# A change to a kernel

A Trainium2 kernel in Tile. Each change is traced through the code before it is run; then its result is given, and at the end why.

## The inputs

From the reference program:

~~~python
D_MODEL = 2048
BATCH = 1
SEQ = 512
DEPTH = 1
HEAD_DIM = 128
ROPE_THETA = 10000.0
BLOCK = 128
A_PATTERNS = ((128, 1), (512, 4), (2048, 16))
A_HEADS_PER_GROUP = 4
A_GROUPS = len(A_PATTERNS)
A_HEADS = A_HEADS_PER_GROUP * A_GROUPS
A_QKV = A_HEADS * HEAD_DIM
A_OUT = A_HEADS_PER_GROUP * HEAD_DIM
B_Q_HEADS = 8
B_KV_HEADS = 2
B_GROUP = B_Q_HEADS // B_KV_HEADS
B_WINDOW = 128
B_Q = B_Q_HEADS * HEAD_DIM
B_KV = B_KV_HEADS * HEAD_DIM
IN_COLS = 3 * A_QKV + B_Q + 2 * B_KV + 2 * D_MODEL
PEER_HEADS = 8
PEER_QDIM = 256
PEER_HALF = PEER_QDIM // 2
N_KEYS = 128
N_EXPERTS = N_KEYS * N_KEYS
PEER_TOPK = 16
PEER_CHUNK = 128
PLE_DIM = 256
LN_EPS = 1e-5
DN_ALPHA = (2 * DEPTH) ** 0.25
DN_BETA = (8 * DEPTH) ** -0.25
kernel_name = "hybrid_dilated_swa_peer_deepnorm"
_drawn_inputs = setup_inputs
def setup_inputs(seed: int = 0) -> dict:
    key = jax.random.key(seed)
    ks = jax.random.split(key, 18)
    f = jnp.float32
    def nrm(k, shape, scale):
        return jax.random.normal(k, shape, f) * scale
    return {
        "x": nrm(ks[0], (BATCH, SEQ, D_MODEL), 1.0),
        "p": nrm(ks[1], (DEPTH, BATCH, SEQ, PLE_DIM), 1.0),
        "w_in": nrm(ks[2], (DEPTH, D_MODEL, IN_COLS), D_MODEL ** -0.5),
        "sinks": nrm(ks[3], (DEPTH, B_Q_HEADS), 0.5),
        "w_branch_a": nrm(ks[4], (DEPTH, A_OUT, D_MODEL), A_OUT ** -0.5),
        "w_branch_b": nrm(ks[5], (DEPTH, B_Q, D_MODEL), B_Q ** -0.5),
        "w_out": nrm(ks[6], (DEPTH, D_MODEL, D_MODEL), DN_BETA * D_MODEL ** -0.5),
        "ln1_g": 1.0 + nrm(ks[7], (DEPTH, D_MODEL), 0.02),
        "ln1_b": nrm(ks[8], (DEPTH, D_MODEL), 0.02),
        "peer_wq": nrm(ks[9], (DEPTH, D_MODEL, PEER_HEADS * PEER_QDIM), D_MODEL ** -0.5),
        "peer_subkeys": nrm(ks[10], (DEPTH, PEER_HEADS, 2, N_KEYS, PEER_HALF), PEER_HALF ** -0.5),
        "peer_u": nrm(ks[11], (DEPTH, N_EXPERTS, D_MODEL), D_MODEL ** -0.5),
        "peer_v": nrm(ks[12], (DEPTH, N_EXPERTS, D_MODEL), DN_BETA * PEER_HEADS ** -0.5),
        "ple_gate": nrm(ks[13], (DEPTH, D_MODEL, D_MODEL), D_MODEL ** -0.5),
        "ple_proj": nrm(ks[14], (DEPTH, PLE_DIM, D_MODEL), DN_BETA * PLE_DIM ** -0.5),
        "ln2_g": 1.0 + nrm(ks[15], (DEPTH, D_MODEL), 0.02),
        "ln2_b": nrm(ks[16], (DEPTH, D_MODEL), 0.02),
    }
def setup_inputs(seed=0):
    import zlib
    import numpy as np
    out = dict(_drawn_inputs(seed))
    spreads = {}
    factors = {'sinks': 8.0, 'ln2_g': 2.748, 'ln2_b': 2.901}
    for name, (base, spread) in spreads.items():
        noise = np.random.default_rng([zlib.crc32(name.encode()), seed]).standard_normal(out[name].shape)
        drawn = base * np.exp(spread * noise) if base else spread * noise
        out[name] = __import__('jax').numpy.asarray(drawn.astype(out[name].dtype))
    for name, factor in factors.items():
        out[name] = (out[name] * factor).astype(out[name].dtype)
    return out
~~~

## The kernel

This version passes the check below. Parts that the changes do not touch are left out, as marked.

~~~python
import math
from contextlib import ExitStack
import concourse.bass as bass
import concourse.tile as tile
from concourse import mybir
from concourse.masks import make_identity
from concourse._compat import with_exitstack
F32 = mybir.dt.float32
F32R = mybir.dt.float32r
BF16 = mybir.dt.bfloat16
U32 = mybir.dt.uint32
AF = mybir.ActivationFunctionType
ALU = mybir.AluOpType
AX = mybir.AxisListType
PSUM = bass.MemoryType.PSUM
DRAM = bass.MemoryType.DRAM
P = 128
T = 512
# ... lines 19 to 26 stand in the diff
NEG = -3.0e38
GE = 8
HK = 128
@with_exitstack
def hybrid_layer(
    ctx: ExitStack,
    tc: tile.TileContext,
    xT: bass.AP,
    x: bass.AP,
    pT: bass.AP,
    w_z: bass.AP,
    w_v: bass.AP,
    rope: bass.AP,
    masks: bass.AP,
    sinks: bass.AP,
    w_br: bass.AP,
    w_out: bass.AP,
    ln1c: bass.AP,
    ln1: bass.AP,
    w_q: bass.AP,
    subk: bass.AP,
    iota: bass.AP,
    u_dense: bass.AP,
    u_rows: bass.AP,
    v_dense: bass.AP,
    v_rows: bass.AP,
    w_gate: bass.AP,
    w_proj: bass.AP,
    ln2: bass.AP,
    out: bass.AP,
):
    nc = tc.nc
    gp = ctx.enter_context(tc.tile_pool(name="gp", bufs=1))
    wp = ctx.enter_context(tc.tile_pool(name="wp", bufs=3))
    pp = ctx.enter_context(tc.tile_pool(name="pp", bufs=8, space=PSUM))
    dp = ctx.enter_context(tc.tile_pool(name="dp", bufs=1, space=DRAM))
    ident = gp.tile([P, P], F32, name="ident")
    make_identity(nc, ident)
    x_rows = x.rearrange("(n r) d -> r n d", r=NT)
    out_rows = out.rearrange("(n r) d -> r n d", r=NT)
    def bank(name, dt=F32):
        return pp.tile([P, 512], dt, tag="ps", name=name)
    last_lo = [None]
    def load_split(src, name, n=1024, eng=None):
        raw = wp.tile([P, 1024], F32, tag="raw", name=f"raw_{name}")
        nc.sync.dma_start(raw[:, :n], src)
        hi = wp.tile([P, 1024], F32R, tag="whi", name=f"whi_{name}")
        lo = wp.tile([P, 1024], F32R, tag="wlo", name=f"wlo_{name}")
        nc.scalar.activation(hi[:, :n], raw[:, :n], AF.Copy)
        last_lo[0] = (eng or nc.vector).tensor_sub(lo[:, :n], raw[:, :n], hi[:, :n])
        return hi, lo
    def mm3(ps, whi, wlo, mhi, mlo, start, stop, **kw):
        nc.tensor.matmul(ps, whi, mhi, start=start, stop=False, **kw)
        nc.tensor.matmul(ps, whi, mlo, start=False, stop=False, **kw)
        nc.tensor.matmul(ps, wlo, mhi, start=False, stop=stop, **kw)
    def slots(name):
# ... lines 83 to 97 stand in the diff
    wf = {}
    for u in range(KB // 2):
        raw = wp.tile([P, 1024], F32, tag="raw", name=f"raw_x{u}")
        nc.sync.dma_start(raw, xT[:, u * 1024:(u + 1) * 1024])
        if u % 4 == 0:
            for i in range(2):
                wf[i] = load_split(w_z[i][:, u * 256:u * 256 + 1024], f"first{i}_{u}")
        rv = raw.rearrange("p (k t) -> p k t", t=T)
        ks = slice(2 * u, 2 * u + 2)
        nc.scalar.activation(xs[0][:, ks, :], rv, AF.Copy)
        nc.vector.tensor_sub(xs[1][:, ks, :], rv, xs[0][:, ks, :])
        for i in range(2):
            hi, lo = wf[i]
            for kb in (2 * u, 2 * u + 1):
                s = slice((kb % 8) * P, (kb % 8 + 1) * P)
                mm3(first[i], hi[:, s], lo[:, s], xs[0][:, kb, :], xs[1][:, kb, :], kb == 0, kb == KB - 1)
    s1 = ctx.enter_context(ExitStack())
    op = s1.enter_context(tc.tile_pool(name="op", bufs=1))
    tp = s1.enter_context(tc.tile_pool(name="tp", bufs=17))
    sp = s1.enter_context(tc.tile_pool(name="sp", bufs=3))
    o_hi = op.tile([P, 12, T], F32R, name="o_hi")
    o_lo = op.tile([P, 12, T], F32R, name="o_lo")
    def t2k(name, dt=F32):
        return tp.tile([P, T], dt, tag="t2k", name=name)
    sa = ExitStack()
    ap_ = sa.enter_context(tc.tile_pool(name="ap", bufs=1))
    vp = sa.enter_context(tc.tile_pool(name="vp", bufs=2))
    rope_t = ap_.tile([P, 2, T], F32, name="rope_t")
# ... lines 126 to 137 left out
    def roped(cb, name, nat):
        ps = first[cb] if cb < 2 else column_block(w_z[cb], xs, name)
# ... lines 140 to 150 left out
    def transposed(blocks, name):
        ps = bank(f"pt_{name}")
        for i, b in enumerate(blocks):
            nc.tensor.transpose(ps[:, i * P:(i + 1) * P], b, ident)
        n = len(blocks) * P
        o = t2k(f"t_{name}")
        nc.scalar.activation(o[:, :n], ps[:, :n], AF.Copy)
        return o
    def store_o(ps, i, nat):
        hi, lo = o_hi[:, i, :], o_lo[:, i, :]
        if nat:
            hi, lo, src = natural(hi), natural(lo), natural_out(ps)
        else:
            src = ps
        nc.scalar.activation(hi, src, AF.Copy)
        nc.vector.tensor_sub(lo, src, hi)
    def score_max(o, s, mask, m):
        nc.vector.tensor_tensor_reduce(
            out=o, in0=s, in1=mask, scale=1.0, scalar=NEG, op0=ALU.add, op1=ALU.max, accum_out=m)
# ... lines 170 to 173 left out
    def a_v(j):
        vps = [bank(f"vps{j}_{tb}") for tb in range(NT)]
        for u in range(KB // 2):
            hi, lo = load_split(w_v[j][:, u * 768:(u + 1) * 768], f"v{j}_{u}", 768)
            for k in range(2):
                kb = 2 * u + k
                s = slice(k * 384, (k + 1) * 384)
                for tb in range(NT):
                    ts = slice(tb * P, (tb + 1) * P)
                    mm3(vps[tb][:, :384], xs[0][:, kb, ts], xs[1][:, kb, ts], hi[:, s], lo[:, s],
                        kb == 0, kb == KB - 1)
        v = vp.tile([P, NT, 384], F32, tag="v", name=f"v{j}")
        for tb in range(NT):
            nc.scalar.activation(v[:, tb, :], vps[tb][:, :384], AF.Copy)
        return v
    def a_scores(j, qk):
# ... lines 190 to 193 left out
        for r in range(NT):
            ps = bank(f"s{j}0{r}")
# ... lines 196 to 198 left out
            p0.append(o)
        for g in (1, 2):
            q, k = qk[g]
            ps = bank(f"s{j}{g}")
            o = t2k(f"p{j}{g}")
            for r in range(NT):
                c = slice(r * P, (r + 1) * P)
                nc.tensor.matmul(ps[:, c], q[:, c], k[:, c], start=True, stop=True)
            for r in range(NT):
                c = slice(r * P, (r + 1) * P)
                score_max(o[:, c], ps[:, c], m_g[g], m[:, g, r:r + 1])
            pr.append(o)
# ... lines 211 to 215 left out
        for r in range(NT):
            c = slice(r * P, (r + 1) * P)
            nc.scalar.activation(p0[r], p0[r], AF.Exp, bias=nm[:, r:r + 1], scale=SC,
                                 accum_out=l[:, 0, r:r + 1])
            for g in (1, 2):
                nc.scalar.activation(pr[g - 1][:, c], pr[g - 1][:, c], AF.Exp, bias=nm[:, r:r + 1],
                                     scale=SC, accum_out=l[:, g, r:r + 1])
# ... lines 223 to 226 left out
        for r in range(NT):
            c = slice(r * P, (r + 1) * P)
# ... lines 229 to 232 left out
    def a_out(j, v, p0, pr):
        po = bank(f"o{j}")
        for rk in range(NT):
            c = slice(rk * P, (rk + 1) * P)
            pt = transposed([p0[r][:, c] for r in range(NT)], f"{j}0{rk}")
            nc.tensor.matmul(po, v[:, rk, 0:P], pt, start=rk == 0, stop=False, skip_group_check=True)
        for g in (1, 2):
            pt = transposed([pr[g - 1][:, r * P:(r + 1) * P] for r in range(NT)], f"{j}{g}")
            for r in range(NT):
                c = slice(r * P, (r + 1) * P)
# ... lines 243 to 245 left out
    prev = None
    for j in range(4):
        qk = a_qk(j)
        if prev is not None:
            a_out(*prev)
        p0, pr = a_scores(j, qk)
        prev = (j, a_v(j), p0, pr)
    vb = vp.tile([P, NT, 384], F32, tag="v", name="vb")
    kbs = []
    for c in range(2):
        kbs.append(roped(24 + c, f"kb{c}", True))
    a_out(*prev)
    for c in range(2):
        ps = column_block(w_z[26 + c], xs, f"vb{c}")
        vt = t2k(f"vbt{c}")
        nc.scalar.activation(natural_out(vt), natural(ps), AF.Copy)
        pt = bank(f"pvb{c}")
        for tb in range(NT):
            nc.tensor.transpose(pt[:, tb * P:(tb + 1) * P], vt[:, tb * P:(tb + 1) * P], ident)
        nc.vector.tensor_copy(vb[:, :, c * P:(c + 1) * P], pt.rearrange("p (b d) -> p b d", d=P))
    def b_scores(h, q):
# ... lines 267 to 270 left out
        for half in range(2):
            ps = bank(f"sb{h}_{half}")
            o = t2k(f"pb{h}_{half}")
            for i in range(2):
                tb = 2 * half + i
                lo = 128 if tb == 0 else 0
                cs = slice(i * 256 + lo, i * 256 + 256)
                nc.tensor.matmul(ps[:, cs], q[:, tb * P:(tb + 1) * P],
                                 k[:, (tb - 1) * P + lo:(tb + 1) * P], start=True, stop=True)
            for i in range(2):
                tb = 2 * half + i
                lo = 128 if tb == 0 else 0
                cs = slice(i * 256 + lo, i * 256 + 256)
                score_max(o[:, cs], ps[:, cs], m_b[:, lo:256], m[:, tb:tb + 1])
            pr.append(o)
        nm = sp.tile([P, NT], F32, tag="bnm", name=f"bnm{h}")
        nc.vector.tensor_scalar(nm, m, SC, sink_t[:, h:h + 1], op0=ALU.mult, op1=ALU.max)
        e = sp.tile([P, NT], F32, tag="be", name=f"be{h}")
        nc.scalar.activation(e, nm, AF.Exp, bias=sink_t[:, h:h + 1], scale=-1.0)
        nc.vector.tensor_scalar_mul(nm, nm, -1.0)
        l = sp.tile([P, NT], F32, tag="bl", name=f"bl{h}")
        for tb in range(NT):
            lo = 128 if tb == 0 else 0
            cs = slice((tb % 2) * 256 + lo, (tb % 2) * 256 + 256)
            a = pr[tb // 2][:, cs]
            nc.scalar.activation(a, a, AF.Exp, bias=nm[:, tb:tb + 1], scale=SC, accum_out=l[:, tb:tb + 1])
        nc.vector.tensor_add(l, l, e)
        nc.vector.reciprocal(l, l)
        for tb in range(NT):
            lo = 128 if tb == 0 else 0
            cs = slice((tb % 2) * 256 + lo, (tb % 2) * 256 + 256)
            a = pr[tb // 2][:, cs]
            nc.vector.tensor_scalar_mul(a, a, l[:, tb:tb + 1])
        return pr
    def b_out(h, pr):
# ... lines 306 to 309 left out
        po = bank(f"ob{h}")
        vs = slice(c * P, (c + 1) * P)
        for tb in range(NT):
            cs = slice(tb * P, (tb + 1) * P)
            nc.tensor.matmul(po[:, cs], vb[:, tb, vs], pc[:, cs], start=tb == 0, stop=False,
                             skip_group_check=True)
        for tb in range(1, NT):
            cs = slice(tb * P, (tb + 1) * P)
            nc.tensor.matmul(po[:, cs], vb[:, tb - 1, vs], pv[:, (tb - 1) * P:tb * P], start=False,
# ... lines 319 to 322 left out
    for h in range(8):
        if h < 7:
            qs.append(roped(29 + h, f"qb{h + 1}", True))
        prs.append(b_scores(h, qs[h]))
        if h:
            b_out(h - 1, prs[h - 1])
    def gates(cb):
        r = []
        for i in range(2):
            ps = column_block(w_z[36 + 2 * cb + i], xs, f"g{cb}_{i}")
            g = t2k(f"g{cb}_{i}")
            nc.scalar.activation(g, ps, AF.Sigmoid)
            r.append(g)
# ... lines 336 to 339 left out
    sa.close()
    mp = s1.enter_context(tc.tile_pool(name="mp", bufs=11))
    def branch(cb, g):
        psa = bank(f"ba{cb}")
        psb = bank(f"bb{cb}")
        for u, n in ((0, 6), (6, 6)):
            hi, lo = load_split(w_br[cb][:, u * P:(u + n) * P], f"br{cb}_{u}", n * P)
            for k in range(n):
                kb = u + k
                s = slice(k * P, (k + 1) * P)
                ps = psa if kb < 4 else psb
                mm3(ps, hi[:, s], lo[:, s], o_hi[:, kb, :], o_lo[:, kb, :], kb in (0, 4), kb in (3, 11))
        m = mp.tile([P, T], F32, tag="mg", name=f"mg{cb}") if cb < 11 else t2k(f"mg{cb}")
# ... lines 353 to 356 left out
    merged = []
    for cb in range(KB):
        if cb + AHEAD < KB:
            pend.append(gates(cb + AHEAD))
        merged.append(branch(cb, pend[cb]))
    ms = slots("m")
    for cb in range(KB):
        nc.scalar.activation(ms[0][:, cb, :], merged[cb], AF.Copy)
        nc.vector.tensor_sub(ms[1][:, cb, :], merged[cb], ms[0][:, cb, :])
    s1.close()
# ... lines 367 to 386 stand in the diff
    nc.scalar.dma_start(lnb, ln1.partition_broadcast(P))
    st = yp.tile([P, NT, 4, 6], F32, name="st")
    mv = yp.tile([P, NT, 3], F32, name="mv")
    hs = ms
    def norm_stats(st_, mv_):
        nc.vector.bn_aggr(mv_[:, 0:2], st_)
        nc.vector.tensor_scalar_add(mv_[:, 1:2], mv_[:, 1:2], EPS)
        nc.scalar.activation(mv_[:, 1:2], mv_[:, 1:2], AF.Sqrt)
        nc.vector.reciprocal(mv_[:, 1:2], mv_[:, 1:2])
    def mix_unit(half, c, u):
        return load_split(w_out[c][:, u * 1024:(u + 1) * 1024], f"wo{half}_{c}_{u}")
    ahead = {}
    def mix(half):
        tbs = (2 * half, 2 * half + 1)
        for c in range(4):
            ps = {tb: bank(f"wo{c}_{tb}") for tb in tbs}
            cs = slice(c * 512, (c + 1) * 512)
            for u in range(KB // 2):
                hi, lo = ahead.pop((half, c, u)) if (half, c, u) in ahead else mix_unit(half, c, u)
                for k in range(2):
                    kb = 2 * u + k
                    s = slice(k * 512, (k + 1) * 512)
                    for tb in tbs:
                        ts = slice(tb * P, (tb + 1) * P)
                        mm3(ps[tb], ms[0][:, kb, ts], ms[1][:, kb, ts], hi[:, s], lo[:, s],
                            kb == 0, kb == KB - 1)
                yield
            if half == 0 and c == 3:
                for u in range(2):
                    ahead[1, 0, u] = mix_unit(1, 0, u)
# ... lines 417 to 441 stand in the diff
            nc.scalar.activation(hs[0][:, kb, hc], t, AF.Copy)
# ... lines 443 to 450 stand in the diff
        pass
    rest = mix(1)
    for _ in range(4):
        next(rest)
    norm1(0)
# ... lines 456 to 485 stand in the diff
    ti = kp.tile([P, NT, 16, 16], U32, name="ti")
# ... lines 487 to 513 stand in the diff
        nc.vector.tensor_copy(tf.rearrange("p h c j -> p (h c) j"), ti[:, tb, 4 * p:4 * p + 4, :])
        bc = k2.tile([P, 2, 32], U32, tag="bc", name=f"bc{tb}_{p}")
        bif = bi[:, tb, 2 * p:2 * p + 2, :].rearrange("p h k -> p (h k)")
        nc.vector.tensor_single_scalar(bc[:, 0, :], bif, 4, op=ALU.logical_shift_right)
        nc.vector.tensor_single_scalar(bc[:, 1, :], bif, 15, op=ALU.bitwise_and)
        bcf = k2.tile([P, 2, 32], F32, tag="bcf", name=f"bcf{tb}_{p}")
        nc.vector.tensor_copy(bcf, bc)
        for half in range(2):
            oh = k2.tile([P, 2, 16, 16], F32, tag="oh", name=f"oh{tb}_{p}_{half}")
            o3 = oh.rearrange("p h k j -> p (h k) j")
            nc.vector.tensor_tensor(
                o3, bcf[:, half, :].unsqueeze(2).to_broadcast([P, 32, 16]),
                io[:, 0:16].unsqueeze(1).to_broadcast([P, 32, 16]), op=ALU.is_equal)
# ... lines 527 to 544 stand in the diff
        den = k2.tile([P, 8], F32, tag="den", name=f"den{tb}")
        nc.vector.tensor_reduce(out=den, in_=g3, op=ALU.add, axis=AX.X)
# ... lines 547 to 563 stand in the diff
                o1 = k3.tile([P, 4, P], F32, tag="o1", name=f"o1_{tb}_{t0}", bufs=4)
                for t1 in range(4):
                    eng = nc.gpsimd if t1 % 2 else nc.vector
                    eng.tensor_scalar(o1[:, t1, :], io, tt[:, 0, t0 + t1:t0 + t1 + 1], None, op0=ALU.is_equal)
                on_act = t4 % 2 == 0
                if on_act:
                    eq = k3.tile([P, 4, P], F32, tag="eq", name=f"eq{tb}_{t0}", bufs=2)
                    nc.vector.tensor_tensor(
                        eq, tt[:, 1, t0:t0 + 4].unsqueeze(2).to_broadcast([P, 4, P]),
                        io.unsqueeze(1).to_broadcast([P, 4, P]), op=ALU.is_equal)
                for t1 in range(4):
                    t = t0 + t1
                    o2 = k3.tile([P, P], F32, tag="o2", name=f"o2_{tb}_{t}", bufs=8)
                    if on_act:
                        nc.scalar.activation(o2, eq[:, t1, :], AF.Copy, scale=tt[:, 2, t:t + 1])
                    else:
                        nc.vector.tensor_scalar(o2, io, tt[:, 1, t:t + 1], tt[:, 2, t:t + 1],
                                                op0=ALU.is_equal, op1=ALU.mult)
# ... lines 582 to 595 stand in the diff
                    for tb in range(NT):
                        ts = slice(tb * P, (tb + 1) * P)
                        mm3(ps[tb], hs[0][:, kb, ts], hs[1][:, kb, ts], hi[:, s], lo[:, s],
# ... lines 599 to 610 stand in the diff
                nc.gpsimd.dma_start(base[tb][:, cs], sg)
            yield
    units = ple_units()
# ... lines 614 to 692 stand in the diff
            i2 = g * GE + e
            if e == 0:
                gt = ap2.tile([P, NB, GE, 16], F32, tag="gt", name=f"gl{i2}", bufs=1)
                nc.scalar.dma_start(gt.rearrange("p b i t -> p b (i t)"), gd[g])
            ps = bank(f"hp{i2}")
            for u in range(2):
                hi, lo = load_split(u_dense[i2][:, u * 1024:(u + 1) * 1024], f"u{i2}_{u}")
# ... lines 700 to 706 stand in the diff
            a3 = a.rearrange("p (b t) -> p b t", t=16)
            nc.vector.tensor_mul(a3, a3, gt[:, :, e, :])
            h = ap2.tile([P, TD], F32R, tag="ah", name=f"ah{i2}", bufs=GE + 2)
            l = ap2.tile([P, TD], F32R, tag="al", name=f"al{i2}", bufs=GE + 2)
            nc.scalar.activation(h, a, AF.Copy)
            nc.vector.tensor_sub(l, a, h)
            a_hi.append(h)
            a_lo.append(l)
            gather_steps()
        if g == NG - 1:
            lng = gp.tile([P, 2, D], F32, tag="slot_lo", name="lng")
# ... lines 718 to 725 stand in the diff
                ws.append(load_split(v_dense[(g * 8 + c) * 2 + u], f"vd{g}_{c}_{u}"))
            for b in range(2):
                db = c * 2 + b
                ps = bank(f"vp{g}_{db}")
                for e in range(GE):
                    hi, lo = ws[e // 4]
                    o = (e % 4) * 256 + b * P
                    s = slice(o, o + P)
                    mm3(ps[:, :TD], hi[:, s], lo[:, s], a_hi[e], a_lo[e], e == 0, e == GE - 1)
                if g == 0:
                    nc.vector.tensor_copy(acc[:, db, :], ps[:, :TD])
                else:
                    nc.vector.tensor_add(acc[:, db, :], acc[:, db, :], ps[:, :TD])
# ... lines 739 to 762 stand in the diff
    nc.vector.max(vals[:, 0:8], a)
    nc.vector.max_index(idx[:, 0:8], vals[:, 0:8], a)
    nc.vector.match_replace(a, vals[:, 0:8], a, NEG)
    nc.vector.max(vals[:, 8:16], a)
    nc.vector.max_index(idx[:, 8:16], vals[:, 8:16], a)
def _layout(inp):
    import numpy as np
    c = np.ascontiguousarray
    g = {k: np.asarray(v) for k, v in inp.items()}
    x = g["x"][0]
    n = np.arange(T)
    perm = (n % P) * NT + n // P
    a = {}
    def moving(m):
        k = m.shape[0] // P
        return c(m.reshape(k, P, m.shape[1]).transpose(1, 0, 2).reshape(P, -1))
    def blocks(m, cols):
        k = m.shape[0] // P
        b = m.shape[1] // cols
        return c(m.reshape(k, P, b, cols).transpose(2, 1, 0, 3).reshape(b, P, k * cols))
    a["xT"] = moving(c(x[perm].T))
    a["x"] = c(x)
    a["pT"] = moving(c(g["p"][0, 0][perm].T))
# ... lines 786 to 790 left out
    kb, vb, qb = 3 * 1536 + 1024, 3 * 1536 + 1280, 3 * 1536
    order += [kb, kb + P, vb, vb + P] + [qb + h * P for h in range(8)]
    ga = 3 * 1536 + 1536
    for b in range(KB):
        order += [ga + b * P, ga + D + b * P]
    wb = w.reshape(KB, P, -1, P)
    a["w_z"] = c(wb[:, :, [o // P for o in order], :].transpose(2, 1, 0, 3).reshape(len(order), P, D))
    va = w[:, 3072:4608].reshape(D, 3, 4, P).transpose(0, 2, 1, 3).reshape(D, 1536)
# ... lines 799 to 807 left out
    for i in range(7):
        d = 4 * (q - k) - (i - 3)
        ms.append((d >= 0) & (d <= 128))
    ms.append(k <= q)
    ms.append((k <= q) & ((q - k) % 4 == 0))
    pos = (np.arange(P) % 32) * 4 + np.arange(P) // 32
    pq, pk = pos[:, None], pos[None, :]
    ms.append(pk > pq)
    ms.append(pk <= pq)
# ... lines 817 to 821 left out
    a["ln1c"] = c(ln1.reshape(2, KB, P).transpose(2, 0, 1))
    a["ln1"] = c(ln1)
    a["w_q"] = blocks(g["peer_wq"][0], P)
# ... lines 825 to 827 left out
    a["u_dense"] = c(u.reshape(P, P, KB, P).transpose(1, 3, 2, 0).reshape(P, P, D))
    a["u_rows"] = c(u)
    v = g["peer_v"][0]
    a["v_dense"] = c(v.reshape(P, P // GE, 2, 4, 8, 256).transpose(1, 4, 2, 0, 3, 5).reshape(-1, P, 1024))
    a["v_rows"] = c(v)
    a["w_gate"] = blocks(g["ple_gate"][0], 512)
    a["w_proj"] = blocks(g["ple_proj"][0], 512)
    a["ln2"] = c(np.stack([g["ln2_g"][0], g["ln2_b"][0]]))
    return a
_INS = ["xT", "x", "pT", "w_z", "w_v", "rope", "masks", "sinks", "w_br", "w_out", "ln1c", "ln1", "w_q", "subk",
        "iota", "u_dense", "u_rows", "v_dense", "v_rows", "w_gate", "w_proj", "ln2"]
def kernel(**inputs):
# ... lines 840 to 845 left out
    for name in _INS:
        arrays[f"in_{name}"] = a[name]
        args.append(nc.dram_tensor(f"in_{name}", a[name].shape, mybir.dt.from_np(a[name].dtype),
                                   kind="ExternalInput").ap())
    args.append(nc.dram_tensor("out_0", (T, D), F32, kind="ExternalOutput").ap())
# ... lines 851 to 853 left out
    return r.results[0]["out_0"].reshape(1, T, D)
~~~

## The check

Each version is built for the chip and then run in the instruction-level simulator with its race detector on. The run must end, and the outputs must be finite and agree with the reference within bounds. A version can fail by a data race, a semaphore race, a deadlock, NaN or inf, wrong values, a read of memory that it has not written, or a refusal by the build. The simulator fills memory that was never written with NaN and refuses most reads of bytes that still belong to an earlier tile. Tile gives a tile its slot at its first write; tiles of one tag take their slots in the order in which the code first writes them, while other ready work may be reordered; a deadlock over slots is found when the kernel is built.

## Change 1, to the kernel above

~~~diff
--- before.py
+++ after.py
@@ -19,8 +19,11 @@
 D = 2048
 KB = D // P
 NT = T // P
-TD = T - P
+GX = 64
+T0 = P + GX
+TD = T - T0
 NB = TD // 16
+HG = P + P * GX // P
 SC = 128.0 ** -0.5
 ALPHA = 2.0 ** 0.25
 EPS = 1e-5
@@ -83,15 +86,17 @@
         hi = gp.tile([P, KB, T], F32R, tag="slot_hi", name=f"{name}_hi")
         lo = gp.tile([P, KB, T], F32R, tag="slot_lo", name=f"{name}_lo")
         return hi, lo
-    def column_block(src, act, name, nk=KB, eng=None, pre=()):
+    def column_block(src, act, name, nk=KB, eng=None, pre=(), ts=slice(0, T)):
         ps = bank(f"ps_{name}")
+        cols = ts.stop - ts.start
         for u in range(0, nk, 8):
             n = min(8, nk - u)
             hi, lo = pre[u // 8] if pre else load_split(src[:, u * P:(u + n) * P], f"{name}_{u}", n * P, eng)
             for k in range(n):
                 kb = u + k
                 s = slice(k * P, (k + 1) * P)
-                mm3(ps, hi[:, s], lo[:, s], act[0][:, kb, :], act[1][:, kb, :], kb == 0, kb == nk - 1)
+                mm3(ps[:, :cols], hi[:, s], lo[:, s], act[0][:, kb, ts], act[1][:, kb, ts],
+                    kb == 0, kb == nk - 1)
         return ps
     xs = slots("x")
     first = [bank("ps_first0"), bank("ps_first1")]
@@ -367,20 +372,20 @@
     s2 = ctx.enter_context(ExitStack())
     h1d = dp.tile([NT, P, D], F32, name="h1d")
     base = dp.tile([NT, P, D], F32, name="base")
-    projd = dp.tile([NT, P, D], F32, name="projd")
     gd = dp.tile([P // GE, P, NB, GE * 16], F32, name="gd")
-    lg = gp.tile([P, HK], F32, name="h1g_gate")
-    eidx = gp.tile([P, HK], U32, name="eidx")
-    act = gp.tile([P, HK], F32, name="act")
+    lg = gp.tile([P, HG], F32, name="h1g_gate")
+    eidx = gp.tile([P, HG], U32, name="eidx")
+    act = gp.tile([P, HG], F32, name="act")
     hp = s2.enter_context(tc.tile_pool(name="hp", bufs=1))
-    h1g = hp.tile([P, D], F32, tag="h1g", name="h1g")
+    rp = s2.enter_context(tc.tile_pool(name="rp", bufs=2))
     s4 = ExitStack()
     kp = s4.enter_context(tc.tile_pool(name="kp", bufs=1))
-    qp = s4.enter_context(tc.tile_pool(name="qp", bufs=2))
     s3 = ExitStack()
     yp = s3.enter_context(tc.tile_pool(name="yp", bufs=1))
     xp = s3.enter_context(tc.tile_pool(name="xp", bufs=3))
-    y = yp.tile([P, NT, D], F32, name="y")
+    h1g = hp.tile([P, D], F32, tag="h1g", name="h1g")
+    y = [h1g, hp.tile([P, D], F32, tag="h1x", name="y1"),
+         yp.tile([P, D], F32, name="y2"), yp.tile([P, D], F32, name="y3")]
     lnc = yp.tile([P, 2, KB], F32, name="lnc")
     nc.scalar.dma_start(lnc, ln1c)
     lnb = yp.tile([P, 2, D], F32, name="lnb")
@@ -417,25 +422,25 @@
             for tb in tbs:
                 xr = xp.tile([P, 512], F32, tag="xr", name=f"xr{c}_{tb}")
                 nc.scalar.dma_start(xr, x_rows[tb][:, cs])
-                nc.vector.scalar_tensor_tensor(y[:, tb, cs], xr, ALPHA, ps[tb], op0=ALU.mult, op1=ALU.add)
-                nc.vector.bn_stats(st[:, tb, c, :], y[:, tb, cs])
+                nc.vector.scalar_tensor_tensor(y[tb][:, cs], xr, ALPHA, ps[tb], op0=ALU.mult, op1=ALU.add)
+                nc.vector.bn_stats(st[:, tb, c, :], y[tb][:, cs])
     def norm1(half):
         for tb in (2 * half, 2 * half + 1):
             norm_stats(st[:, tb, :, :].rearrange("p a b -> p (a b)"), mv[:, tb, :])
             if tb % 2 == 0:
-                nc.vector.tensor_scalar(y[:, tb, :], y[:, tb, :], mv[:, tb, 0:1], mv[:, tb, 1:2],
+                nc.vector.tensor_scalar(y[tb], y[tb], mv[:, tb, 0:1], mv[:, tb, 1:2],
                                         op0=ALU.subtract, op1=ALU.mult)
             else:
                 nc.vector.scalar_tensor_tensor(mv[:, tb, 2:3], mv[:, tb, 0:1], -1.0, mv[:, tb, 1:2],
                                                op0=ALU.mult, op1=ALU.mult)
-                nc.scalar.activation(y[:, tb, :], y[:, tb, :], AF.Identity, bias=mv[:, tb, 2:3],
+                nc.scalar.activation(y[tb], y[tb], AF.Identity, bias=mv[:, tb, 2:3],
                                      scale=mv[:, tb, 1:2])
         hc = slice(half * 256, (half + 1) * 256)
         for kb in range(KB):
             ps = bank(f"ht{half}_{kb}")
             for i in range(2):
                 nc.tensor.transpose(ps[:, i * P:(i + 1) * P],
-                                    y[:, 2 * half + i, kb * P:(kb + 1) * P], ident)
+                                    y[2 * half + i][:, kb * P:(kb + 1) * P], ident)
             t = xp.tile([P, 256], F32, tag="ht", name=f"ht{half}_{kb}")
             nc.vector.tensor_scalar(t, ps[:, 0:256], lnc[:, 0, kb:kb + 1], lnc[:, 1, kb:kb + 1],
                                     op0=ALU.mult, op1=ALU.add)
@@ -443,8 +448,8 @@
             nc.vector.tensor_sub(hs[1][:, kb, hc], t, hs[0][:, kb, hc])
     def spread(half):
         for tb in (2 * half, 2 * half + 1):
-            o = h1g if tb == 0 else y[:, tb, :]
-            nc.gpsimd.tensor_mul(o, y[:, tb, :], lnb[:, 0, :])
+            o = y[tb]
+            nc.gpsimd.tensor_mul(o, o, lnb[:, 0, :])
             nc.gpsimd.tensor_add(o, o, lnb[:, 1, :])
             nc.gpsimd.dma_start(h1d[tb], o)
     for _ in mix(0):
@@ -456,30 +461,24 @@
     spread(0)
     for _ in rest:
         pass
-    pj_hi = yp.tile([P, 2, T], F32R, name="pj_hi")
-    pj_lo = yp.tile([P, 2, T], F32R, name="pj_lo")
+    pre_q = [load_split(w_q[0][:, u * 1024:(u + 1) * 1024], f"wq0_{u}") for u in range(2)]
+    norm1(1)
+    spread(1)
+    s3.close()
+    h1x = hp.tile([P, D], F32, tag="h1x", name="h1x")
+    for i in range(2):
+        nc.scalar.dma_start(h1x[i * GX:(i + 1) * GX, :], h1d[1][0:GX, :])
+    ep = s4.enter_context(tc.tile_pool(name="ep", bufs=2))
+    pj_hi = ep.tile([P, 2, T], F32R, name="pj_hi", bufs=1)
+    pj_lo = ep.tile([P, 2, T], F32R, name="pj_lo", bufs=1)
+    sq = ExitStack()
+    qp = sq.enter_context(tc.tile_pool(name="qp", bufs=2))
+    k2 = sq.enter_context(tc.tile_pool(name="k2", bufs=2))
     raw = wp.tile([P, 1024], F32, tag="raw", name="raw_p")
     nc.sync.dma_start(raw, pT)
     rv = raw.rearrange("p (k t) -> p k t", t=T)
     nc.scalar.activation(pj_hi, rv, AF.Copy)
     nc.vector.tensor_sub(pj_lo, rv, pj_hi)
-    for c in range(4):
-        phi, plo = load_split(w_proj[c], f"pj{c}")
-        for tb in range(NT):
-            ts = slice(tb * P, (tb + 1) * P)
-            pj = bank(f"pj{c}_{tb}")
-            for k in range(2):
-                s = slice(k * 512, (k + 1) * 512)
-                mm3(pj, pj_hi[:, k, ts], pj_lo[:, k, ts], phi[:, s], plo[:, s], k == 0, k == 1)
-            o = xp.tile([P, 512], F32, tag="pj", name=f"pjs{c}_{tb}")
-            nc.scalar.activation(o, pj, AF.Copy)
-            nc.gpsimd.dma_start(projd[tb][:, c * 512:(c + 1) * 512], o)
-    pre_q = [load_split(w_q[0][:, u * 1024:(u + 1) * 1024], f"wq0_{u}") for u in range(2)]
-    norm1(1)
-    spread(1)
-    s3.close()
-    k2 = s4.enter_context(tc.tile_pool(name="k2", bufs=2))
-    k3 = s4.enter_context(tc.tile_pool(name="k3", bufs=3))
     io = kp.tile([P, P], F32, name="io")
     nc.scalar.dma_start(io, iota)
     tv = kp.tile([P, NT, 16, 16], F32, name="tv")
@@ -487,27 +486,28 @@
     ix = kp.tile([P, 2, NT, HK], F32, name="ix")
     bv = kp.tile([P, NT, 8, 16], F32, name="bv")
     bi = kp.tile([P, NT, 8, 16], U32, name="bi")
-    def key_scores(hc, q):
-        sk = qp.tile([P, P], F32, tag="sk", name=f"sk{hc}")
+    def key_scores(half, hc, q):
+        tbs = (2 * half, 2 * half + 1)
+        sk = qp.tile([P, P], F32, tag="sk", name=f"sk{half}_{hc}")
         nc.scalar.dma_start(sk, subk[hc])
-        pss = bank(f"pss{hc}")
-        for tb in range(NT):
-            c = slice(tb * P, (tb + 1) * P)
+        pss = bank(f"pss{half}_{hc}")
+        for i in range(2):
+            c = slice(i * P, (i + 1) * P)
             nc.tensor.matmul(pss[:, c], q[:, c], sk, start=True, stop=True)
-        s = qp.tile([P, T], F32, tag="s", name=f"s{hc}")
-        nc.scalar.activation(s, pss, AF.Copy)
-        for tb in range(NT):
-            top16(nc, s[:, tb * P:(tb + 1) * P], tv[:, tb, hc, :], ti[:, tb, hc, :])
+        s = qp.tile([P, 2 * P], F32, tag="s", name=f"s{half}_{hc}")
+        nc.scalar.activation(s, pss[:, :2 * P], AF.Copy)
+        for i, tb in enumerate(tbs):
+            top16(nc, s[:, i * P:(i + 1) * P], tv[:, tb, hc, :], ti[:, tb, hc, :])
         if hc % 2:
             h = hc // 2
-            for tb in range(NT):
+            for tb in tbs:
                 cand = k2.tile([P, 16, 16], F32, tag="cand", name=f"cand{tb}_{h}")
                 nc.vector.tensor_tensor(
                     cand, tv[:, tb, 2 * h, :].unsqueeze(2).to_broadcast([P, 16, 16]),
                     tv[:, tb, 2 * h + 1, :].unsqueeze(1).to_broadcast([P, 16, 16]), op=ALU.add)
                 top16(nc, cand.rearrange("p a b -> p (a b)"), bv[:, tb, h, :], bi[:, tb, h, :])
         if hc % 4 == 3:
-            for tb in range(NT):
+            for tb in tbs:
                 lookup(tb, hc // 4)
     def lookup(tb, p):
         tf = k2.tile([P, 2, 2, 16], F32, tag="tf", name=f"tf{tb}_{p}")
@@ -527,18 +527,8 @@
             nc.vector.tensor_tensor(oh, oh, tf[:, :, half, :].unsqueeze(2).to_broadcast([P, 2, 16, 16]),
                                     op=ALU.mult)
             nc.vector.tensor_reduce(out=ix[:, half, tb, 32 * p:32 * p + 32], in_=o3, op=ALU.add, axis=AX.X)
-    prev = None
-    for hc in range(16):
-        ps = column_block(w_q[hc], hs, f"wq{hc}", eng=nc.gpsimd if hc >= 3 else None,
-                          pre=pre_q if hc == 0 else ())
-        q = qp.tile([P, T], F32, tag="q", name=f"q{hc}")
-        nc.scalar.activation(q, ps, AF.Copy)
-        if prev is not None:
-            key_scores(*prev)
-        prev = (hc, q)
     def experts(tb):
-        fill(2)
-        gt = lg if tb == 0 else k2.tile([P, HK], F32, tag="gt", name=f"gt{tb}", bufs=3)
+        gt = kp.tile([P, HK], F32, name=f"gt{tb}") if tb else lg[:, 0:HK]
         g3 = gt.rearrange("p (h k) -> p h k", k=16)
         nc.vector.tensor_tensor(g3, bv[:, tb], bv[:, tb, :, 0:1].to_broadcast([P, 8, 16]), op=ALU.subtract)
         nc.scalar.activation(gt, gt, AF.Exp)
@@ -547,17 +537,70 @@
         nc.vector.reciprocal(den, den)
         nc.vector.tensor_mul(g3, g3, den.unsqueeze(2).to_broadcast([P, 8, 16]))
         return ix[:, 0, tb, :], ix[:, 1, tb, :], gt
+    state = {}
+    def gather(k, table, name):
+        row = rp.tile([P, D], F32, tag="row", name=name)
+        nc.gpsimd.indirect_dma_start(out=row, out_offset=None, in_=table,
+                                     in_offset=bass.IndirectOffsetOnAxis(ap=eidx[:, k:k + 1], axis=0))
+        return row
+    def gather_step(n):
+        if n < HG:
+            row = gather(n, u_rows, f"ur{n}")
+            nc.vector.scalar_tensor_tensor(row, row, 1.0, h1g if n < HK else h1x, op0=ALU.mult, op1=ALU.mult,
+                                           accum_out=act[:, n:n + 1])
+            return
+        if n == HG:
+            nc.scalar.activation(act, act, AF.Gelu)
+            nc.vector.tensor_mul(act, act, lg)
+            a0 = hp.tile([P, D], F32, tag="h1g", name="accg")
+            nc.gpsimd.dma_start(a0, base[0])
+            ax = hp.tile([P, D], F32, tag="h1x", name="accx")
+            nc.gpsimd.memset(ax[GX:P, :], 0.0)
+            nc.gpsimd.dma_start(ax[0:GX, :], base[1][0:GX, :])
+            state["acc"] = (a0, ax)
+        k = n - HG
+        row = gather(k, v_rows, f"vr{k}")
+        o = state["acc"][k >= HK]
+        nc.vector.scalar_tensor_tensor(o, row, act[:, k:k + 1], o, op0=ALU.mult, op1=ALU.add)
+    steps = [0, 0]
+    def gather_to(n):
+        while steps[1] < min(n, 2 * HG):
+            with tc.issue_after(last_lo[0].ins):
+                gather_step(steps[1])
+            steps[1] += 1
+    picks = {}
+    def half_keys(half, early):
+        prev = None
+        for hc in range(16):
+            ps = column_block(w_q[hc], hs, f"wq{half}_{hc}",
+                              eng=nc.gpsimd if hc >= 3 or half else None,
+                              pre=pre_q if not half and hc == 0 else (),
+                              ts=slice(half * 2 * P, (half + 1) * 2 * P))
+            q = qp.tile([P, 2 * P], F32, tag="q", name=f"q{half}_{hc}")
+            nc.scalar.activation(q, ps[:, :2 * P], AF.Copy)
+            if prev is not None:
+                key_scores(half, *prev)
+            prev = (hc, q)
+            if early:
+                gather_to(steps[1] + early)
+        if half:
+            fill(2)
+        key_scores(half, *prev)
+        for tb in (2 * half, 2 * half + 1):
+            picks[tb] = experts(tb)
     gdw = gd.rearrange("g p b i -> p g b i")
     def dense_gates(tb):
         i1, i2, gt = picks[tb]
         ps = bank(f"pit{tb}")
         for i, a in enumerate((i1, i2, gt)):
             nc.tensor.transpose(ps[:, i * P:(i + 1) * P], a, ident)
-        tt = k2.tile([P, 3, P], F32, tag="tt", name=f"tt{tb}")
+        tt = k3.tile([P, 3, P], F32, tag="tt", name=f"tt{tb}", bufs=2)
         nc.vector.tensor_copy(tt, ps[:, 0:384].rearrange("p (a t) -> p a t", t=P))
-        for b in range(8):
+        for b in range(GX // 16 if tb == 1 else 0, 8):
             fill(1 if (tb * 8 + b) % 4 else 0)
-            sg = k2.tile([P, P, 16], F32, tag="sg", name=f"sg{tb}_{b}")
+            if (tb * 8 + b) % 2:
+                gather_to(steps[1] + 3)
+            sg = k3.tile([P, P, 16], F32, tag="sg", name=f"sg{tb}_{b}", bufs=2)
             for t4 in range(4):
                 ps = bank(f"pg{tb}_{b}_{t4}")
                 t0 = b * 16 + t4 * 4
@@ -582,14 +625,13 @@
                     nc.tensor.matmul(ps[:, t1 * P:(t1 + 1) * P], o1[:, t1, :], o2, start=True, stop=True)
                 nc.scalar.activation(sg[:, :, t4 * 4:(t4 + 1) * 4].rearrange("p i t -> p t i"),
                                      ps.rearrange("p (t i) -> p t i", i=P), AF.Copy)
-            nc.sync.dma_start(gdw[:, :, (tb - 1) * 8 + b, :], sg.rearrange("p (g i) t -> p g (i t)", i=GE))
+            nc.sync.dma_start(gdw[:, :, tb * 8 + b - T0 // 16, :], sg.rearrange("p (g i) t -> p g (i t)", i=GE))
     def ple_units():
         for c in range(4):
             cs = slice(c * 512, (c + 1) * 512)
             ps = [bank(f"pg{c}_{tb}") for tb in range(NT)]
             for u in range(KB // 2):
-                hi, lo = load_split(w_gate[c][:, u * 1024:(u + 1) * 1024], f"pg{c}_{u}",
-                                    eng=nc.gpsimd if c * 8 + u < 32 else None)
+                hi, lo = load_split(w_gate[c][:, u * 1024:(u + 1) * 1024], f"pg{c}_{u}", eng=nc.gpsimd)
                 for k in range(2):
                     kb = 2 * u + k
                     s = slice(k * 512, (k + 1) * 512)
@@ -599,12 +641,16 @@
                             kb == 0, kb == KB - 1)
                 if u < KB // 2 - 1:
                     yield
+            phi, plo = load_split(w_proj[c], f"pj{c}")
             for tb in range(NT):
-                hr = k2.tile([P, 512], F32, tag="hr", name=f"hr{c}_{tb}")
+                ts = slice(tb * P, (tb + 1) * P)
+                pj = bank(f"pj{c}_{tb}")
+                for k in range(2):
+                    s = slice(k * 512, (k + 1) * 512)
+                    mm3(pj, pj_hi[:, k, ts], pj_lo[:, k, ts], phi[:, s], plo[:, s], k == 0, k == 1)
+                hr = ep.tile([P, 512], F32, tag="hr", name=f"hr{c}_{tb}")
                 nc.sync.dma_start(hr, h1d[tb][:, cs])
-                pj = k2.tile([P, 512], F32, tag="pj", name=f"pjr{c}_{tb}")
-                nc.sync.dma_start(pj, projd[tb][:, cs])
-                sg = k2.tile([P, 512], F32, tag="psg", name=f"psg{c}_{tb}", bufs=4)
+                sg = ep.tile([P, 512], F32, tag="psg", name=f"psg{c}_{tb}")
                 nc.scalar.activation(sg, ps[tb], AF.Sigmoid)
                 nc.vector.tensor_mul(sg, pj, sg)
                 nc.vector.scalar_tensor_tensor(sg, hr, ALPHA, sg, op0=ALU.mult, op1=ALU.add)
@@ -614,79 +660,62 @@
     def fill(n):
         for _ in range(n):
             next(units, None)
-    fill(2)
-    key_scores(*prev)
-    fill(1)
-    picks = [experts(0)]
-    ef = k2.tile([P, HK], F32, tag="ef", name="ef")
-    nc.vector.scalar_tensor_tensor(ef, picks[0][0], 128.0, picks[0][1], op0=ALU.mult, op1=ALU.add)
-    nc.vector.tensor_copy(eidx, ef)
-    for tb in range(1, NT):
-        picks.append(experts(tb))
+    half_keys(0, 0)
+    ef = k2.tile([P, 2, HK], F32, tag="ef", name="ef", bufs=1)
+    for tb in range(2):
+        nc.vector.scalar_tensor_tensor(ef[:, tb, :], picks[tb][0], 128.0, picks[tb][1], op0=ALU.mult, op1=ALU.add)
+    nc.vector.tensor_copy(eidx[:, 0:HK], ef[:, 0, :])
+    for i in range(P // GX):
+        ps_, ks = slice(i * GX, (i + 1) * GX), slice(i * GX, (i + 1) * GX)
+        nc.vector.tensor_copy(eidx[ps_, HK:HG], ef[0:GX, 1, ks])
+        nc.vector.tensor_copy(lg[ps_, HK:HG], picks[1][2][0:GX, ks])
+    half_keys(1, 2)
+    sq.close()
+    k3 = s4.enter_context(tc.tile_pool(name="k3", bufs=3))
     for tb in range(1, NT):
         dense_gates(tb)
     fill(32)
     s4.close()
     accp = s2.enter_context(tc.tile_pool(name="accp", bufs=1))
-    rp = s2.enter_context(tc.tile_pool(name="rp", bufs=2))
     acc = accp.tile([P, KB, TD], F32, name="acc")
     s5 = ExitStack()
     ap2 = s5.enter_context(tc.tile_pool(name="ap2", bufs=2))
-    def gather(k, table, name):
-        row = rp.tile([P, D], F32, tag="row", name=name)
-        nc.gpsimd.indirect_dma_start(out=row, out_offset=None, in_=table,
-                                     in_offset=bass.IndirectOffsetOnAxis(ap=eidx[:, k:k + 1], axis=0))
-        return row
-    state = {}
-    def gather_step(n):
-        if n < HK:
-            row = gather(n, u_rows, f"ur{n}")
-            nc.vector.scalar_tensor_tensor(row, row, 1.0, h1g, op0=ALU.mult, op1=ALU.mult,
-                                           accum_out=act[:, n:n + 1])
-            return
-        if n == HK:
-            nc.scalar.activation(act, act, AF.Gelu)
-            nc.vector.tensor_mul(act, act, lg)
-            state["acc"] = hp.tile([P, D], F32, tag="h1g", name="accg")
-            nc.gpsimd.dma_start(state["acc"], base[0])
-        k = n - HK
-        row = gather(k, v_rows, f"vr{k}")
-        nc.vector.scalar_tensor_tensor(state["acc"], row, act[:, k:k + 1], state["acc"],
-                                       op0=ALU.mult, op1=ALU.add)
     NG = P // GE
-    steps = [0, 0]
+    calls = [0, steps[1]]
     def gather_steps():
-        steps[0] += 1
-        while steps[1] < min(2 * HK, steps[0] * 2 * HK // (NG * 16 - 16)):
-            with tc.issue_after(last_lo[0].ins):
-                gather_step(steps[1])
-            steps[1] += 1
+        calls[0] += 1
+        gather_to(calls[1] + calls[0] * (2 * HG - calls[1]) // (NG * 16 - 16))
     lng = None
-    st2 = accp.tile([P, NT, 4, 6], F32, name="st2")
-    mv2 = accp.tile([P, NT, 3], F32, name="mv2")
+    st2 = accp.tile([P, NT + 1, 4, 6], F32, name="st2")
+    mv2 = accp.tile([P, NT + 1, 3], F32, name="mv2")
+    nc.vector.memset(mv2, 1.0)
+    used = {0: P, 1: P - GX, 2: P, 3: P, 4: GX}
     z = {}
+    span = {1: (GX, P), 2: (0, P), 3: (0, P)}
     def stats2(lo, hi):
         for tb in range(lo, hi):
-            nc.vector.bn_aggr(mv2[:, tb, 0:2], st2[:, tb, :, :].rearrange("p a b -> p (a b)"))
+            k = used[tb]
+            nc.vector.bn_aggr(mv2[:k, tb, 0:2], st2[:k, tb, :, :].rearrange("p a b -> p (a b)"))
         v = mv2[:, lo:hi, 1]
         nc.vector.tensor_scalar_add(v, v, EPS)
         nc.scalar.activation(v, v, AF.Sqrt)
         nc.vector.reciprocal(v, v)
         return nc.vector.scalar_tensor_tensor(mv2[:, lo:hi, 2], mv2[:, lo:hi, 0], -1.0, v,
                                               op0=ALU.mult, op1=ALU.mult)
-    def finish(zt, tb, c, n, shared):
+    def finish(zt, st, dst, c, n, shared):
         cs = slice(c, c + n)
         o = zt[:, cs]
+        k = o.shape[0]
         if shared:
-            nc.scalar.activation(o, o, AF.Identity, bias=mv2[:, tb, 2:3], scale=mv2[:, tb, 1:2])
-            nc.vector.tensor_mul(o, o, lng[:, 0, cs])
-            nc.gpsimd.tensor_add(o, o, lng[:, 1, cs])
+            nc.scalar.activation(o, o, AF.Identity, bias=mv2[:k, st, 2:3], scale=mv2[:k, st, 1:2])
+            nc.vector.tensor_mul(o, o, lng[:k, 0, cs])
+            nc.gpsimd.tensor_add(o, o, lng[:k, 1, cs])
         else:
-            nc.vector.scalar_tensor_tensor(o, o, mv2[:, tb, 0:1], lng[:, 0, cs],
+            nc.vector.scalar_tensor_tensor(o, o, mv2[:k, st, 0:1], lng[:k, 0, cs],
                                            op0=ALU.subtract, op1=ALU.mult)
-            nc.vector.scalar_tensor_tensor(o, o, mv2[:, tb, 1:2], lng[:, 1, cs],
+            nc.vector.scalar_tensor_tensor(o, o, mv2[:k, st, 1:2], lng[:k, 1, cs],
                                            op0=ALU.mult, op1=ALU.add)
-        nc.sync.dma_start(out_rows[tb][:, cs], o)
+        nc.sync.dma_start(dst[:, cs], o)
     for g in range(NG):
         a_hi, a_lo = [], []
         for e in range(GE):
@@ -700,7 +729,7 @@
                 for k in range(8):
                     kb = u * 8 + k
                     s = slice(k * P, (k + 1) * P)
-                    mm3(ps[:, :TD], hi[:, s], lo[:, s], hs[0][:, kb, P:T], hs[1][:, kb, P:T],
+                    mm3(ps[:, :TD], hi[:, s], lo[:, s], hs[0][:, kb, T0:T], hs[1][:, kb, T0:T],
                         kb == 0, kb == KB - 1)
             a = ap2.tile([P, TD], F32, tag="a", name=f"a{i2}")
             nc.scalar.activation(a, ps[:, :TD], AF.Gelu)
@@ -718,8 +747,9 @@
             nc.sync.dma_start(lng, ln2.partition_broadcast(P))
             zs = gp.tile([P, NT - 1, D], F32, tag="slot_hi", name="zs")
             for tb in range(1, NT):
-                z[tb] = zs[:, tb - 1, :]
-                nc.sync.dma_start(z[tb], base[tb])
+                lo_, hi_ = span[tb]
+                z[tb] = zs[0:hi_ - lo_, tb - 1, :]
+                nc.sync.dma_start(z[tb], base[tb][lo_:hi_, :])
         for c in range(8):
             ws = []
             for u in range(GE // 4):
@@ -739,24 +769,32 @@
             if g == NG - 1 and c % 2:
                 for tb in range(1, NT):
                     ps = bank(f"zt{tb}_{c}")
+                    lo_, hi_ = span[tb]
+                    k = hi_ - lo_
                     for i in range(4):
-                        nc.tensor.transpose(ps[:, i * P:(i + 1) * P],
-                                            acc[:, 2 * c - 2 + i, (tb - 1) * P:tb * P], ident)
+                        nc.tensor.transpose(ps[:k, i * P:(i + 1) * P],
+                                            acc[:, 2 * c - 2 + i, tb * P + lo_ - T0:tb * P + hi_ - T0], ident)
                     cs = slice(c // 2 * 512, c // 2 * 512 + 512)
-                    nc.vector.tensor_add(z[tb][:, cs], z[tb][:, cs], ps)
-                    nc.vector.bn_stats(st2[:, tb, c // 2, :], z[tb][:, cs])
+                    nc.vector.tensor_add(z[tb][:, cs], z[tb][:, cs], ps[:k, :])
+                    nc.vector.bn_stats(st2[:k, tb, c // 2, :], z[tb][:, cs])
             gather_steps()
         if g == NG - 1:
-            for c in range(4):
-                nc.vector.bn_stats(st2[:, 0, c, :], state["acc"][:, c * 512:(c + 1) * 512])
-            stats2(0, 1)
-            finish(state["acc"], 0, 0, D, False)
+            a0, ax = state["acc"]
+            up = rp.tile([P, D], F32, tag="row", name="up")
+            nc.sync.dma_start(up[0:GX, :], ax[GX:P, :])
+            nc.vector.tensor_add(ax[0:GX, :], ax[0:GX, :], up[0:GX, :])
+            for st, zt, dst in ((0, a0, out_rows[0]), (NT, ax[0:GX, :], out_rows[1][0:GX, :])):
+                for c in range(4):
+                    nc.vector.bn_stats(st2[:zt.shape[0], st, c, :], zt[:, c * 512:(c + 1) * 512])
+                stats2(st, st + 1)
+                finish(zt, st, dst, 0, D, False)
     ready = stats2(1, NT)
     with tc.issue_after(ready.ins):
         for n in (0, 1024):
             for tb in range(1, NT):
                 for c in (0, 512):
-                    finish(z[tb], tb, n + c, 512, c == 0)
+                    lo_, hi_ = span[tb]
+                    finish(z[tb], tb, out_rows[tb][lo_:hi_, :], n + c, 512, c == 0)
     s5.close()
     s2.close()
 def top16(nc, a, vals, idx):
~~~

### Trace

**Step 1. The diff, hunk by hunk.**
- Constants: `GX`=64, `T0`=192, `TD`=320, `NB`=20, `HG`=128+64=192.
- `column_block`: a column range `ts`, with output `ps[:, :cols]`.
- Allocation: `projd` dropped, `lg/eidx/act` widened to 192 columns, `rp` opened early, `y` split into four tiles, two of them in `hp` (tags `h1g`, `h1x`).
- mix, `norm1`, `spread`: index `y[tb]` and work in place.
- `h1x` loaded from `h1d[1]`; pools `ep`, `qp`, `k2` opened after `s3.close()`.
- `key_scores`, `half_keys`: each half handles 256 tokens.
- `experts`: gates in `kp` or `lg`.
- gather: 192 columns, accumulators `a0` and `ax`, started earlier.
- `dense_gates`: skips four blocks of tb 1; `gd` index becomes `tb * 8 + b - T0 // 16`.
- `ple_units`: projection computed in place, read from PSUM.
- Tail: `mv2/st2` get a fifth entry, `span`, partial partitions, `up`.

**Step 2. Half blocks.** Half 0 has `ts`=0:256 and half 1 has 256:512. `cols`=256, and `q` copies `ps[:, :2 * P]`, exactly the written columns. In `key_scores` i=0,1 reads q 0:128 and 128:256, and `tbs` is (0,1) or (2,3). `norm1(half)` wrote those `hs` columns through `hc`. At hc=15 the loop leaves `prev`, which `key_scores(half, *prev)` finishes; `lookup` therefore runs at hc 3, 7, 11 and 15 for both tbs. For both tbs of the half, all of their `ix`, `bv` is written before `experts`.

**Step 3. Does y in place lose anything?** `norm1(0)` transposes `y[0]`, `y[1]` before `spread(0)` multiplies them, and Tile tracks the WAR. `h1g` then holds finished h1 for tb 0. `y1` is stored to `h1d[1]` before tile `h1x` takes the same slot, whose release waits for that store. Both loads of `h1x` read `h1d[1][0:GX, :]`, a tracked DRAM write. Partitions 0–63 and 64–127 are both filled.

**Step 4. Packing.** i=0 puts picks 0:64 of tokens 0–63 on partitions 0–63, columns 128:192. i=1 puts picks 64:128 of the same tokens on partitions 64–127. `lg` and `h1x` follow the same map. The copies shift from start partition 0 to 64 over 64 partitions with one input, so the two-input quadrant hazard does not apply. The Trainium skill does not describe a bar on such a quadrant-aligned shift. All 192 columns of `eidx` and `lg` are written before `half_keys(1, 2)` gathers.

**Step 5. Gather count.** Half 1 does 16×2=32 steps. In `dense_gates` odd indices are 13, 15 for tb 1 and four each for tb 2, 3: ten times 3 makes 30. Start of the main loop: 62. Call 1 gives 62+322//240=63; call 120 gives 62+161=223; call 240 gives 384, the end. There are 256 calls, so all steps finish by the end of g=14. Step 192 falls near call 97, after `fill(32)` has written `base`. At that step all 192 columns of `act` have been produced, `accg` replaces `h1g` and `accx` replaces `h1x` after their last read. `ax[GX:P]` is cleared and `ax[0:GX]` loaded, so each base row counts once. No uninitialised accumulator remains.

**Step 6. Can the two row slots or `issue_after` lock?** Gather n+2 waits for the VectorE read of row n. That read needs only gather n and `h1g`/`h1x`. The added edge goes backwards to an already traced `last_lo` instruction, on whichever engine that was. No forward edge arises. Pending `pre_q` occupies two of three `whi` slots; `raw_p` uses only tag `raw`, and hc=0 consumes both before another split.

**Step 7. PLE.** Eight yields per c, 32 in all; `fill(2)`, the dense fills and `fill(32)` exhaust them. At u=7 four banks are held and one `pj` bank is added per tb, five of eight live at once, each released by its multiply. `tensor_mul(sg, pj, sg)` has one PSUM input, the permitted number. `ep` lives until `s4.close()`, so `pj_hi`, `pj_lo` survive.

**Step 8. Gate tiles.** `kp.tile([P, HK], F32, name=f"gt{tb}")` has no tag in a one-buffer pool, and gt1, gt2, gt3 are live together. Would they share one slot and deadlock? A default tag taken from the target variable would do so. Here explicit names differ, and tiles such as `y2`/`y3` sit in a list with no variable at all. The printed code tags explicitly wherever differently named tiles must share. Distinct names acting as tags is the consistent reading, but no printed line proves it; a residual risk.

**Step 9. Dense indices.** tb 1, b 4 writes block 12-12=0; tb 2, b 0 gives 4; tb 3, b 7 gives 19, the last of `NB`=20. Matmuls read `hs[..., T0:T]`, 320 columns, inside one bank. Tail transposes take acc columns 0:64, 64:192, 192:320, matching `base[1][64:128]` and whole rows. tb 1 outputs `ps[:64]`; `z[1]` starts at partition 0, as do `lng[:k]` and `mv2[:k]`.

**Step 10. Partial statistics.** `stats2` touches all partitions of `mv2`, but `memset(mv2, 1.0)` covers the unwritten ones. `st2[:k]` is read only where written. `up[0:GX]` alone is written and read, and the add has both inputs at partition 0. Output rows 0–63 and 64–127 of tb 1 are disjoint and complete.

**Step 11. Space, bytes per partition.** `gp`: 512+65536+2304=68352; `wp` 36864; sum 105216. `hp`+`rp` add 32768: 137984.
- y phase: `kp` 512+4096·3+2048·2+1536=18432, `yp` and `xp` about 42560: 198976.
- Dense phase: 137984+18432+`ep` 16384=172800. `k3` is tt 3072, sg 16384, o1 8192, eq 4096, o2 4096=35840. Total 208640 against about 208 KiB, about 4,200 left.
- Main loop: 137984+20480+544+38400=197408.
- Branch phase: 105216+49152+34816+`mp` 22528=211712, leaving about 1,100 for `sp`. The diff added 768 in `gp`. The printed `sp` tags are three of four floats; the attention A ones are left out. With three buffers, about 11 units of 32 bytes fit; about ten seem needed.
- Attention phase: `vp` 12288 and `rope_t` 4096 bring 205568, and eleven masks, if held whole, 5632: 211200. Similar, tight, and partly unseen.

**Step 12. Weighing.** Indices, coverage and lifetimes agree. Two risks remain, both at build: space in the branch phase, with about 1,100 bytes for `sp`, and the untagged gates. The riskiest new access is the shared accumulator `ax`, closed by `nc.gpsimd.memset(ax[GX:P, :], 0.0)` and the copy into `up`. The forecast is a pass.

Verdict before the run: it passes the check (chance of passing: 77 in 100).

### Result

The version passed the check. It also gave the right result on a Trainium2 chip.

## Why change 1 passed

A near version read memory that it had not written, or went out of bounds:

~~~text
RuntimeError: Attempt to read data for sbuf tensor st2_15212 (id: 2220) accessed memory that's potentially conflicting with
  - pj_hi_8939 (line 472, id: 1143)
~~~

From that version to this one:

~~~diff
--- before.py
+++ after.py
@@ -689,9 +689,12 @@
     st2 = accp.tile([P, NT + 1, 4, 6], F32, name="st2")
     mv2 = accp.tile([P, NT + 1, 3], F32, name="mv2")
+    nc.vector.memset(mv2, 1.0)
+    used = {0: P, 1: P - GX, 2: P, 3: P, 4: GX}
     z = {}
     span = {1: (GX, P), 2: (0, P), 3: (0, P)}
     def stats2(lo, hi):
         for tb in range(lo, hi):
-            nc.vector.bn_aggr(mv2[:, tb, 0:2], st2[:, tb, :, :].rearrange("p a b -> p (a b)"))
+            k = used[tb]
+            nc.vector.bn_aggr(mv2[:k, tb, 0:2], st2[:k, tb, :, :].rearrange("p a b -> p (a b)"))
         v = mv2[:, lo:hi, 1]
         nc.vector.tensor_scalar_add(v, v, EPS)
~~~

The easiest place to break is the tail statistics. The split gives `span[1]` and entry 4 only 64 partitions each, so `bn_stats` writes `st2[:k, ...]` with k=64 there. The near version still ran `bn_aggr` over `st2[:, tb, :, :]`, all 128 partitions. Partitions 64 to 127 of those entries had no write, and their bytes lay where `pj_hi` had lived before `s4.close()`. The message names exactly that: a read of `st2` that conflicts with `pj_hi`. It does not say which entry; likely entry 4, since `stats2(st, st + 1)` with st=`NT` is traced before `stats2(1, NT)`.

`used = {0: P, 1: P - GX, 2: P, 3: P, 4: GX}` and `mv2[:k, tb, 0:2], st2[:k, tb, :, :]` cut the read to the written rows. That leaves the upper half of `mv2` for entries 1 and 4 without a `bn_aggr` result, while `v = mv2[:, lo:hi, 1]` and the final product still run over every partition. `nc.vector.memset(mv2, 1.0)` gives them finite bytes. The cut without the memset was not run. `finish` reads only `mv2[:k, ...]`, so the filler never reaches an output.

The rule, most reads need a write of those very partitions by the present tile, comes from the check as stated and from the message.

The trace in hindsight. The forecast was right. Step 10 decided it: it names both the `[:k]` reads of `st2` and the memset, though it does not quote `used`; step 12 then ranks `ax` as riskiest, while the near run shows `st2` was.

Step 6 is false in "That read needs only gather n and `h1g`/`h1x`": for n of 192 or more it needs `act[:, k:k + 1]` and `a0` or `ax`. Those are earlier writes, so no cycle follows.

The sums of steps 5, 9 and 11 recount the same. Step 8 guessed that names separate the `gt` tiles, and step 11 rested on left-out `sp` and mask lines; the pass settles that the build found neither a slot deadlock nor a lack of space. Step 4's partition shift is also settled, by the right result on the chip.

To carry over. When a change splits a 128-row block into partial-partition pieces, compare the partition range of every later reader, statistics included, with the range its producer now writes. Where a following whole-tile operation stays uncut, find the line that fills its remaining rows.
